# Warm-up work at the start, double-buffered weight-block sums, and a rescheduled hand-over from the output projection to the value product

A Trainium2 kernel in raw Bass, reviewed for correctness before it was run.

## The reference

~~~python
import math
import jax, jax.numpy as jnp
from jax import lax
import numpy as np
D_MODEL = 2048
BATCH = 1
SEQ = 512
DEPTH = 2
CHUNK = 64
Q_BLOCK = 2 * CHUNK
N_A = (DEPTH + 1) // 2
N_B = DEPTH - N_A
D_RNN = 5 * D_MODEL // 4
LRU_BLOCKS = 10
LRU_BW = D_RNN // LRU_BLOCKS
CONV_W = 4
LRU_C = 8.0
N_HEADS = 16
HEAD_DIM = 128
D_ATTN = N_HEADS * HEAD_DIM
EPS = 1e-6
kernel_name = "hawk_stickbreak_yoco_trunk"
def _rmsnorm(x, g):
    xf = x.astype(jnp.float32)
    y = xf * lax.rsqrt(jnp.mean(xf * xf, axis=-1, keepdims=True) + EPS)
    return (y * g.astype(jnp.float32)).astype(x.dtype)
def _causal_depthwise_conv(xb, w, b):
    kernel = w[:, None, :].astype(xb.dtype)
    y = lax.conv_general_dilated(
        xb, kernel, window_strides=(1,), padding=[(CONV_W - 1, 0)],
        dimension_numbers=("NWC", "WIO", "NWC"), feature_group_count=xb.shape[-1])
    return y + b.astype(xb.dtype)
def _block_diag(xb, w, b):
    bsz, s, _ = xb.shape
    xr = xb.reshape(bsz, s, LRU_BLOCKS, LRU_BW)
    y = jnp.einsum("bsnc,ncd->bsnd", xr, w.astype(xb.dtype)).reshape(bsz, s, D_RNN)
    return y + b.astype(xb.dtype)
def _rg_lru(xb, w_r, b_r, w_i, b_i, lam):
    r = jax.nn.sigmoid(_block_diag(xb, w_r, b_r).astype(jnp.float32))
    i = jax.nn.sigmoid(_block_diag(xb, w_i, b_i).astype(jnp.float32))
    log_a = -LRU_C * r * jax.nn.softplus(-lam.astype(jnp.float32))
    a = jnp.exp(log_a)
    mult = jnp.sqrt(jnp.maximum(-jnp.expm1(2.0 * log_a), 0.0))
    u = mult * (i * xb.astype(jnp.float32))
    def combine(left, right):
        a1, b1 = left
        a2, b2 = right
        return a1 * a2, a2 * b1 + b2
    _, h = lax.associative_scan(combine, (a, u), axis=1)
    return h.astype(xb.dtype)
def _stick_breaking_attention(q, k, v):
    bsz, s, h, dh = q.shape
    n_blocks = s // Q_BLOCK
    scale = 1.0 / math.sqrt(dh)
    qb = q.reshape(bsz, n_blocks, Q_BLOCK, h, dh).transpose(1, 0, 2, 3, 4)
    starts = jnp.arange(n_blocks, dtype=jnp.int32) * Q_BLOCK
    key_pos = jnp.arange(s, dtype=jnp.int32)
    def one_block(args):
        start, qblk = args
        z = jnp.einsum("bqhd,bkhd->bhqk", qblk, k).astype(jnp.float32) * scale
        q_pos = start + jnp.arange(Q_BLOCK, dtype=jnp.int32)
        causal = key_pos[None, :] < q_pos[:, None]
        log_keep = jnp.where(causal, jax.nn.log_sigmoid(-z), 0.0)
        later = lax.cumsum(log_keep, axis=3, reverse=True) - log_keep
        weights = jnp.where(causal, jnp.exp(jax.nn.log_sigmoid(z) + later), 0.0)
        return jnp.einsum("bhqk,bkhd->bqhd", weights.astype(v.dtype), v)
    out = lax.map(one_block, (starts, qb))
    return out.transpose(1, 0, 2, 3, 4).reshape(bsz, s, h, dh)
def setup_inputs(seed: int = 0) -> dict:
    key = jax.random.key(seed)
    ks = jax.random.split(key, 20)
    def nrm(k, shape, scale):
        return jax.random.normal(k, shape, jnp.float32) * scale
    x = nrm(ks[0], (BATCH, SEQ, D_MODEL), 1.0)
    a_norm = 1.0 + nrm(ks[1], (N_A, D_MODEL), 0.01)
    a_w_in = nrm(ks[2], (N_A, D_MODEL, 2 * D_RNN), D_MODEL ** -0.5)
    a_conv_w = nrm(ks[3], (N_A, CONV_W, D_RNN), CONV_W ** -0.5)
    a_conv_b = nrm(ks[4], (N_A, D_RNN), 0.01)
    a_w_r = nrm(ks[5], (N_A, LRU_BLOCKS, LRU_BW, LRU_BW), LRU_BW ** -0.5)
    a_b_r = nrm(ks[6], (N_A, D_RNN), 0.01)
    a_w_i = nrm(ks[7], (N_A, LRU_BLOCKS, LRU_BW, LRU_BW), LRU_BW ** -0.5)
    a_b_i = nrm(ks[8], (N_A, D_RNN), 0.01)
    u = jax.random.uniform(ks[9], (N_A, D_RNN), jnp.float32, minval=0.9, maxval=0.999)
    a_root = u ** (1.0 / LRU_C)
    a_lambda = jnp.log(a_root) - jnp.log1p(-a_root)
    a_w_out = nrm(ks[10], (N_A, D_RNN, D_MODEL), D_RNN ** -0.5)
    kv_norm = 1.0 + nrm(ks[11], (D_MODEL,), 0.01)
    w_kv = nrm(ks[12], (D_MODEL, 2 * D_ATTN), D_MODEL ** -0.5)
    b_norm = 1.0 + nrm(ks[13], (N_B, D_MODEL), 0.01)
    b_w_in = nrm(ks[14], (N_B, D_MODEL, 2 * D_ATTN), D_MODEL ** -0.5)
    b_w_out = nrm(ks[15], (N_B, D_ATTN, D_MODEL), D_ATTN ** -0.5)
    final_norm = 1.0 + nrm(ks[16], (D_MODEL,), 0.01)
    return {
        "x": x, "a_norm": a_norm, "a_w_in": a_w_in, "a_conv_w": a_conv_w,
        "a_conv_b": a_conv_b, "a_w_r": a_w_r, "a_b_r": a_b_r, "a_w_i": a_w_i,
        "a_b_i": a_b_i, "a_lambda": a_lambda, "a_w_out": a_w_out,
        "kv_norm": kv_norm, "w_kv": w_kv, "b_norm": b_norm, "b_w_in": b_w_in,
        "b_w_out": b_w_out, "final_norm": final_norm,
    }
def reference(x, a_norm, a_w_in, a_conv_w, a_conv_b, a_w_r, a_b_r, a_w_i, a_b_i,
              a_lambda, a_w_out, kv_norm, w_kv, b_norm, b_w_in, b_w_out, final_norm):
    bsz, s, _ = x.shape
    k = v = None
    for layer in range(DEPTH):
        if layer < N_A:
            h = _rmsnorm(x, a_norm[layer])
            proj = h @ a_w_in[layer].astype(x.dtype)
            xb, gate = proj[..., :D_RNN], proj[..., D_RNN:]
            xb = _causal_depthwise_conv(xb, a_conv_w[layer], a_conv_b[layer])
            y = _rg_lru(xb, a_w_r[layer], a_b_r[layer], a_w_i[layer], a_b_i[layer],
                        a_lambda[layer])
            x = x + (y * jax.nn.silu(gate)) @ a_w_out[layer].astype(x.dtype)
            if layer == N_A - 1:
                kv = _rmsnorm(x, kv_norm) @ w_kv.astype(x.dtype)
                k = kv[..., :D_ATTN].reshape(bsz, s, N_HEADS, HEAD_DIM)
                v = kv[..., D_ATTN:].reshape(bsz, s, N_HEADS, HEAD_DIM)
        else:
            lb = layer - N_A
            h = _rmsnorm(x, b_norm[lb])
            proj = h @ b_w_in[lb].astype(x.dtype)
            q = proj[..., :D_ATTN].reshape(bsz, s, N_HEADS, HEAD_DIM)
            gate = proj[..., D_ATTN:]
            o = _stick_breaking_attention(q, k, v).reshape(bsz, s, D_ATTN)
            x = x + (o * jax.nn.silu(gate)) @ b_w_out[lb].astype(x.dtype)
    return _rmsnorm(x, final_norm)
_drawn_inputs = setup_inputs
def setup_inputs(seed=0):
    import zlib
    import numpy as np
    out = dict(_drawn_inputs(seed))
    spreads = {}
    factors = {'a_norm': 8.0,
     'a_b_r': 8.0,
     'a_b_i': 8.0,
     'kv_norm': 8.0,
     'b_norm': 8.0,
     'final_norm': 5.808}
    for name, (base, spread) in spreads.items():
        noise = np.random.default_rng([zlib.crc32(name.encode()), seed]).standard_normal(out[name].shape)
        drawn = base * np.exp(spread * noise) if base else spread * noise
        out[name] = __import__('jax').numpy.asarray(drawn.astype(out[name].dtype))
    for name, factor in factors.items():
        out[name] = (out[name] * factor).astype(out[name].dtype)
    return out
~~~

## The kernel before

This version passed the check below.

Parts that the change does not touch are left out, as marked.

~~~python
from contextlib import ExitStack
import concourse.bass as bass
from concourse import mybir
F32 = mybir.dt.float32
F32R = mybir.dt.float32r
ACT = mybir.ActivationFunctionType
ALU = mybir.AluOpType
AX = mybir.AxisListType
P = 128
S = 512
D = 2048
R = 2560
KD = D // P
KR = R // P
TT = S // P
HEADS = 16
PAIRS = HEADS // 2
BLOCKS = 10
EPS = 1e-6
LRU_C = 8.0
SCALE = float(P) ** -0.5
RING = 4
AHEAD = 12
LOOK = AHEAD - RING
TURN = 10
# ... lines 26 to 31 left out
UEND = U4 + N4
C_CONV, C_CB, C_BR, C_BI, C_LAM, C_GKV, C_GB, C_GA = 0, 80, 100, 120, 140, 160, 176, 192
NC = 208
GAIN_ROWS, A_ROWS, B_ROWS = (C_GA, KD), (0, C_BI), (C_BI, C_GA - C_BI)
X_CHUNKS = (0, 2, 4, 8, 12, 16)
FULL_GROUPS, U_HALF, U_LAST = 3, 48, 56
Z_AT = {3: (4, 0), 2: (5, 0), 0: (5, 384), 1: (6, 0)}
WT_AT = {0: (4, 0), 1: (5, 0), 3: (5, 384), 2: (6, 0)}
W_OFF = {0: 0, 1: 128, 2: 384, 3: 768}
K_OFF = {0: 0, 1: 129, 2: 386, 3: 771}
WT_OFF = {0: 0, 1: 512, 3: 896, 2: 1024}
BANK_COLS = ((4, 0, 512), (5, 512, 512), (6, 1024, 256))
I_ORDER = (3, 2, 0, 1)
LINE_GAP = 64
V_STORE, V_LOAD = 9, 18
NEXT = {1: 2, 3: 4}
VG, VP = 2, KD // 2
NO = 7 * VP
VOPS = VG * NO
VRING, AHEAD_V = 6, 5
S1, S2, S3, S4 = range(4)
STAT_AT, SPREAD_AT = 42, 48
S2_HI_AT = {2: 4, 3: 5, 4: 7, 5: 9, 6: 11, 7: 13}
S3_HI_AT = {i: 8 + 2 * i for i in range(VP)}
S1_HI_AT = {i: 13 + 2 * i for i in range(VP)}
S4_HI_AT = {i: 30 + 3 * i for i in range(VP)}
T1, T2, T3, T4 = range(4)
T_IN, T_SUM, T_OUT = 16, 3, 24
def operand(q):
    g, o = divmod(q, NO)
    if o < 2 * VP:
        return g, o // 2, ("p1", "p6")[o % 2]
    if o < 4 * VP:
        return g, o // 2 - VP, ("p7", "p5")[o % 2]
    return g, (o - 4 * VP) // 3, ("p2", "p4", "p3")[(o - 4 * VP) % 3]
OPERAND = {operand(q): q for q in range(VOPS)}
LOG1P_TERMS = (1 / 17, 1 / 15, 1 / 13, 1 / 11, 1 / 9, 1 / 7, 1 / 5, 1 / 3)
def build(nc, x, a_norm, a_w_in, a_conv_w, a_conv_b, a_w_r, a_b_r, a_w_i, a_b_i, a_lambda, a_w_out,
          kv_norm, w_kv, b_norm, b_w_in, b_w_out, final_norm, out):
    with ExitStack() as ctx:
        def sb(name, shape, dt=F32, scope=ctx):
            return scope.enter_context(nc.sbuf_tensor(name, shape, dt))
        def gap(name, size, scope=ctx):
            sb(name, [P, size // 4], F32, scope)
        def sem(name):
            return ctx.enter_context(nc.semaphore(name))
# ... lines 78 to 88 left out
        gap("after_small", LINE_GAP)
        rb = sb("rb", [P, S])
        stage = sb("stage", [P, RING, 512])
        w_hi = sb("w_hi", [P, RING, 512], F32R)
        w_lo = sb("w_lo", [P, RING, 512], F32R)
        x_hi = sb("x_hi", [P, KD, S], F32R)
        x_lo = sb("x_lo", [P, KD, S], F32R)
        with ExitStack() as mem_s:
            s_lo = sb("s_lo", [P, 4, VP, 256], F32R, mem_s)
            s2_hi = sb("s2_hi", [P, 2, 256], F32R, mem_s)
        with ExitStack() as mem_r:
            s_raw = sb("s_raw", [P, 4, VP, 256], F32, mem_r)
        with ExitStack() as mem0:
            xraw = sb("xraw", [P, TT, D], F32, mem0)
            rows_a = sb("rows_a", [P, P], F32, mem0)
            rows_b = sb("rows_b", [P, P], F32, mem0)
            rows_g = sb("rows_g", [P, P], F32, mem0)
        with ExitStack() as mem1:
            xc_hi = sb("xc_hi", [P, 2, S], F32R, mem1)
# ... lines 108 to 114 left out
        with ExitStack() as mem12:
            gap("below_y", 38 * 1024, mem12)
            with ExitStack() as mem_y:
                y_hi = sb("y_hi", [P, KR, S], F32R, mem_y)
                y_lo = sb("y_lo", [P, KR, S], F32R, mem_y)
                with ExitStack() as mem2:
                    x1 = sb("x1", [P, 2, S], F32, mem2)
                    sq = sb("sq", [P, 2, S], F32, mem2)
                    acc = sb("acc", [P, S], F32, mem2)
            with ExitStack() as mem_b:
                gap("below_b_raw", 2 * (2 * KR - 4) * 1024, mem_b)
                b_raw = sb("b_raw", [P, 4, 512], F32, mem_b)
            with ExitStack() as mem_v:
                v_f = sb("v_f", [P, TT, 1024], F32, mem_v)
                s_hi = sb("s_hi", [P, 4 * VP - 2, 256], F32R, mem_v)
                v_whi = sb("v_whi", [P, VRING - RING, 512], F32R, mem_v)
                v_wlo = sb("v_wlo", [P, VRING - RING, 512], F32R, mem_v)
                v_stage = sb("v_stage", [P, VRING - RING, 512], F32, mem_v)
        u2 = x1
        with ExitStack() as mem34:
            o_hi = sb("o_hi", [P, HEADS, S], F32R, mem34)
            o_lo = sb("o_lo", [P, HEADS, S], F32R, mem34)
            x1_f = sb("x1_f", [P, 4, S], F32, mem34)
            with ExitStack() as mem3:
                q_hi = sb("q_hi", [P, 2, S], F32R, mem3)
                q_lo = sb("q_lo", [P, 2, S], F32R, mem3)
                k_hi = sb("k_hi", [P, 2, S], F32R, mem3)
                k_lo = sb("k_lo", [P, 2, S], F32R, mem3)
                v_hi = sb("v_hi", [P, TT, 2 * P], F32R, mem3)
# ... lines 144 to 157 left out
        ps = [ctx.enter_context(nc.psum_tensor(f"ps{b}", [P, S], F32)) for b in range(8)]
# ... lines 159 to 206 left out
        g_taken = sem("g_taken")
        g_sig = sem("g_sig")
        sg_ready = sem("sg_ready")
        qk_f = sem("qk_f")
        qk_hi_ready = sem("qk_hi_ready")
        qk_lo_ready = sem("qk_lo_ready")
        s_step = sem("s_step")
        s_hi_ready = [sem(f"s{n + 1}_hi_ready") for n in range(4)]
        s_lo_ready = [sem(f"s{n + 1}_lo_ready") for n in range(4)]
        b_in = sem("b_in")
        t_made = sem("t_made")
        t_out = sem("t_out")
        op_full = [sem(f"op_full{n}") for n in range(VRING)]
        op_hi = sem("op_hi")
        op_lo = sem("op_lo")
        op_used = sem("op_used")
        p6_taken = sem("p6_taken")
        u2_ready = sem("u2_ready")
        u3_ready = sem("u3_ready")
        c22_ready = sem("c22_ready")
        c11_taken = sem("c11_taken")
# ... lines 228 to 263 left out
        def bank3(half, j):
            return 2 * ((3 * half + j // 8) % 2)
        def ahead(phase, n, last, q):
            u = q + AHEAD
            if u < n or not last:
                return phase, u % n, u
            return NEXT[phase], u - n, u
        def s_high(which, i):
            if which == S2:
                return s2_hi[:, i, :] if i < 2 else s_hi[:, i - 2, :]
            return s_hi[:, VP - 2 + VP * (S1, S3, S4).index(which) + i, :]
        def v_staged(q):
            slot = q % VRING
            return stage[:, slot, :] if slot < RING else v_stage[:, slot - RING, :]
        def v_weights(q):
            slot = q % VRING
            return ((w_hi[:, slot, :], w_lo[:, slot, :]) if slot < RING else
                    (v_whi[:, slot - RING, :], v_wlo[:, slot - RING, :]))
        def kv_gain(k):
            return cT[:, C_GKV + k:C_GKV + k + 1]
        t_scratch = nc.dram_tensor("t_scratch", (4, VP * P, VG * 512), F32).ap()
        v_scratch = nc.dram_tensor("v_scratch", (S, D), F32).ap().rearrange("(t p) n -> p t n", p=P)
        block = ctx.enter_context(nc.Block())
        @block.sync
        def _(sp):
            def load(src, j, first, u):
                if not first:
                    sp.wait_ge(lo_ready, u - RING + 1)
                dst = stage[:, j % RING, :]
                if src.shape[0] == 2 * P:
                    dst = dst.rearrange("p (k c) -> p k c", k=2)
                    src = src.rearrange("(k p) c -> p k c", p=P)
                sp.dma_start(dst, src).then_inc(stage_full[j % RING], 16)
            def at(col, width=256):
                return bass.ds(col if isinstance(col, int) else sp.snap(col), width)
# ... lines 299 to 304 left out
            def src3(p, j):
                w, half = ((b_w_in[0], 0), (w_kv, 0), (b_w_in[0], 1))[j // 8]
                w = w.rearrange("r (n c) -> n r c", c=256)
                return w[at(p + half * PAIRS, 1), 256 * (j % 8):256 * (j % 8) + 256, :].rearrange("n r c -> (n r) c")
            def rows_of(dst, first, src, signal):
                sp.dma_start(dst[first:first + src.shape[0], :], src).then_inc(signal, 16)
            def load_x(c):
                a, b = P * X_CHUNKS[c], P * X_CHUNKS[c + 1]
# ... lines 313 to 321 left out
                load(src1(0, c), c, True, c)
            load_x(4)
            for dst, first, src in ((rows_a, 0, a_conv_w.rearrange("a k (t p) -> (a k t) p", p=P)),
                                    (rows_a, 80, by_tile(a_conv_b)), (rows_a, 100, by_tile(a_b_r)),
                                    (rows_b, 0, by_tile(a_b_i)), (rows_b, 20, by_tile(a_lambda)),
                                    (rows_b, C_GKV - C_BI, kv_norm.rearrange("(t p) -> t p", p=P)),
                                    (rows_b, C_GB - C_BI, by_tile(b_norm))):
                rows_of(dst, first, src, rows_in)
            def blocks_in(it, c):
                if not isinstance(it, int) or 4 * it + c:
                    sp.wait_ge(t_out, it * 256 + 64 * c)
                rows = w_kv.rearrange("(n r) c -> n r c", r=4 * P)
                for n, (odd, half) in enumerate(((0, 0), (0, 1), (1, 1), (1, 0))):
                    row, col = P * (2 * (c // 2) + odd), D + 1024 * (c % 2) + 512 * half
                    src = rows[at(it, 1), row:row + P, col:col + 512].rearrange("n r c -> (n r) c")
                    sp.dma_start(b_raw[:, n, :], src).then_inc(b_in, 16)
            def sums_out(it, c):
                sp.wait_ge(t_made, it * 20 + (5 * c + 5))
                for n, which in ((1, T1), (2, T2), (0, T3), (3, T4)):
                    dst = t_scratch[which].rearrange("(n r) c -> n r c", r=2 * P)
                    dst = dst[at(it, 1), P * (c // 2):P * (c // 2) + P, 512 * (c % 2):512 * (c % 2) + 512]
                    sp.dma_start(dst.rearrange("n r c -> (n r) c"), b_raw[:, n, :]).then_inc(t_out, 16)
            def block_sums(it, j, first=False, last=False):
                for c in range(4):
                    for at_j, step in ((T_OUT, sums_out), (T_IN, blocks_in)):
                        n, e = divmod(9 * c + at_j, N1)
                        if e == j and not (first and n) and not (last and not n):
                            step(it - n if isinstance(it, int) or n == 0 else sp.snap(it - n), c)
            for j in range(RING, N1):
                load(src1(j // 18, j), j, False, U1 + j)
                block_sums(0, j, first=True)
            with sp.Fori(1, B1 - 1) as it:
                for j in range(N1):
                    load(src1(it * 2 + j // 18, j), j, False, it * N1 + (U1 + j))
                    block_sums(it, j)
# ... lines 357 to 364 left out
            V_STORES = ([(t, 0) for t in (0, 1)] + [(t, 1) for t in (2, 3)] + [(t, 0) for t in (2, 3)]
# ... lines 366 to 374 left out
            def operand_load(q):
                g, i, name = operand(q)
                slot = q % VRING
                if q >= VRING:
                    sp.wait_ge(op_lo, q - VRING + 1)
                elif slot < RING:
                    sp.wait_ge(lo_ready, U3 - RING + slot + 1)
                else:
                    sp.wait_ge(w_used, U3)
                if q == 0:
                    sp.wait_ge(t_out, 16 * 4 * VP * VG)
                if name in ("p1", "p2", "p3"):
                    odd, half = {"p1": (0, 0), "p2": (1, 0), "p3": (1, 1)}[name]
                    row, col = P * (2 * i + odd), D + 1024 * g + 512 * half
                    src = w_kv[row:row + P, col:col + 512]
                else:
                    src = t_scratch[{"p5": T1, "p6": T2, "p7": T3, "p4": T4}[name]]
                    src = src[P * i:P * i + P, 512 * g:512 * g + 512]
                sp.dma_start(v_staged(q), src).then_inc(op_full[slot], 16)
            def v_load(p):
                sp.dma_start(f(v_lo[:, :, :]), v_scratch[:, :, at(p * (2 * P), 2 * P)]).then_inc(v_in, 16)
# ... lines 396 to 399 left out
            for j in range(N3):
                if j < RING:
                    sp.wait_ge(op_lo, VOPS - RING + j + 1)
                load(src3(0, j), j, False, U3 + j)
                if j == V_STORE:
                    v_store(1)
                if j == V_LOAD:
                    sp.wait_ge(v_stored, 16 * 8 * VG)
                    v_load(0)
            with sp.Fori(1, PAIRS) as it:
# ... lines 410 to 431 left out
                    sp.dma_start(o_v[t, :, c:c + D // 2], x2[:, t, c:c + D // 2]).then_inc(stored, 16)
            sp.wait_ge(stored, 16 * 2 * TT)
        @block.tensor
        def _(pe):
            def product(dst, a_hi, a_lo, b_hi, b_lo, start, stop, check=True):
                for n, (a, b) in enumerate(((a_hi, b_hi), (a_hi, b_lo), (a_lo, b_hi))):
                    mm = pe.matmul(dst, a, b, start=start and n == 0, stop=stop and n == 2,
                                   skip_group_check=not check)
                return mm
            def unit_t(j, u, bank, m_hi, m_lo, k0, k_end):
                pe.wait_ge(lo_ready, u + 1)
                s = j % RING
                for kk in range(2):
                    for m in range(2):
                        c = 256 * kk + P * m
                        mm = product(ps[bank + m][:, :], w_hi[:, s, c:c + P], w_lo[:, s, c:c + P],
                                     m_hi[:, k0 + kk, :], m_lo[:, k0 + kk, :],
                                     k0 + kk == 0, k0 + kk == k_end - 1)
                mm.then_inc(w_used, 1)
            def turn_rows(rows, piece):
                c, n = piece
                return pe.transpose(ps[3][:, c:c + n], rows[0:n, :], ident[0:n, 0:n])
            def turn_x(k0):
                if k0 in X_CHUNKS:
                    pe.wait_ge(x_in[X_CHUNKS.index(k0)], 16)
                for k in (k0, k0 + 1):
                    if k >= 4:
                        pe.wait_ge(x_lo_ready, k - 3)
                    for t in range(TT):
                        mm = pe.transpose(ps[4 + k % 4][:, P * t:P * t + P], xraw[:, t, P * k:P * k + P],
                                          ident[:, :])
                    mm.then_inc(x_turned, 1)
            def spread(nth, bank):
                pe.wait_ge(diag_ready, nth)
                pe.matmul(bank[:, :], ones[:, :], diag[:, :, :].rearrange("p t n -> p (t n)"),
                          start=True, stop=True).then_inc(rs_spread, 1)
            def unit1(it, j):
                u = it * N1 + (U1 + j)
                b, jj = j // 18, j % 18
                if jj < 16:
                    unit_t(j, u, 2 * (jj // 8), x_hi, x_lo, 2 * (jj % 8), KD)
                else:
                    if jj == 16:
                        pe.wait_ge(xc_lo_ready, it * 4 + (2 * b + 2))
                    unit_t(j, u, 4 + 2 * (jj - 16), xc_hi, xc_lo, 0, 2)
            pe.wait_ge(id_made, 3)
            pe.wait_ge(gain_in, 16)
            turn_rows(rows_g, GAIN_ROWS).then_inc(rows_turned, 1)
            turn_x(0)
            for j in range(8):
                if j < 7:
                    turn_x(2 * j + 2)
                if j == 3:
                    pe.wait_ge(table_ready, 1)
                    pe.wait_ge(rows_in, 16 * 7)
                    turn_rows(rows_a, A_ROWS)
                    turn_rows(rows_b, B_ROWS).then_inc(rows_turned, 1)
                pe.wait_ge(x_lo_ready, 2 * j + 2)
                unit1(0, j)
            for j in range(8, TURN):
# ... lines 492 to 504 left out
            V_LEFT = {"p1": (x_hi, x_lo, 0, 0, (2, 3)), "p2": (x_hi, x_lo, 1, 0, (2, 3)),
                      "p4": (x_hi, x_lo, 1, 256, (4, 5))}
            V_SUM = {"p6": (S2, (0, 1)), "p7": (S3, (4, 5)), "p5": (S1, (6, 7)), "p3": (S4, (6, 7))}
            def value_product(q):
# ... lines 509 to 514 left out
                if name == "p2" and i == 0:
                    pe.wait_ge(u2_ready, 2 * g + 2)
                    pe.wait_ge(x1_lo_ready, KD)
                if name == "p6" and g and i == 0:
                    pe.wait_ge(rb_ready, 2)
# ... lines 520 to 527 left out
                if name in V_SUM and g == 0:
                    pe.wait_ge(s_lo_ready[V_SUM[name][0]], i + 1)
                pe.wait_ge(op_lo, q + 1)
                hi_w, lo_w = v_weights(q)
                for t in range(2):
# ... lines 533 to 616 left out
            def unit4(j):
# ... lines 618 to 627 left out
                for kk in range(heads):
                    for t in range(TT):
# ... lines 630 to 635 left out
                        mm = product(ps[4 * (c % 2) + t][:, 0:w], o_hi[:, k + kk, P * t:P * t + P],
                                     o_lo[:, k + kk, P * t:P * t + P], w_hi[:, s, w * kk:w * kk + w],
                                     w_lo[:, s, w * kk:w * kk + w], False, k + kk == KD - 1, check=False)
                mm.then_inc(w_used, 1)
            def last_columns():
                pe.wait_ge(x1_f_ready, KD)
                for t in range(TT):
                    add_x1(ps[t], t, KD - 2, 2)
                    for j in range(8):
# ... lines 645 to 647 left out
                        for kk in range(2):
                            k, c = 2 * j + kk, 256 * kk
                            mm = product(ps[t][:, 0:256], o_hi[:, k, P * t:P * t + P], o_lo[:, k, P * t:P * t + P],
                                         hi_w[:, j % 4, c:c + 256], lo_w[:, j % 4, c:c + 256],
                                         False, k == KD - 1, check=False)
                    mm.then_inc(tile_done, 1)
            pair_rest(B3 - 1, 0, lambda j: proj3(B3 - 1, 1, j))
            pair_rest(B3 - 1, 1, unit4)
# ... lines 656 to 659 left out
        def _(act):
# ... lines 661 to 669 left out
            def hi(phase, j, u):
                act.wait_ge(stage_full[u % RING], 16 * (u // RING + 1))
                if u >= RING:
                    act.wait_ge(w_used, u - RING + 1)
                split_hi(phase, j, u % RING)
            def hi_at(phase, n, base, it, last, q):
                ph, j, off = ahead(phase, n, last, q)
                slot = off % RING
                first = base + off - slot
                act.wait_ge(stage_full[slot], it * (4 * n) + (4 * first + 16))
                act.wait_ge(w_used, it * n + (base + off - RING + 1))
                split_hi(ph, j, slot)
            def x_parts(a, b):
                for k in range(a, b):
                    act.wait_ge(x_turned, k + 1)
                    nc.scalar.copy(x_hi[:, k, :], ps[4 + k % 4][:, :]).then_inc(x_hi_ready, 1)
            act.wait_ge(table_ready, 1)
            hi(1, 0, U1)
            for j in range(8):
                x_parts(2 * j, 2 * j + 2)
                if j:
                    hi(1, j, U1 + j)
                if j == 7:
                    hi(1, 8, U1 + 8)
                if j == 4:
                    act.wait_ge(lam_exp, 1)
# ... lines 696 to 705 left out
            def work1(it, pos):
# ... lines 707 to 716 left out
                if pos in range(18, 26) or pos in range(36, 44):
# ... lines 718 to 720 left out
                    if rel == 0:
                        act.wait_ge(w_used, it * N1 + (U1 + 18 * b + 18))
                        for m in range(2):
                            act.wait_ge(gate_ready, it * 4 + (2 * b + m + 1))
# ... lines 725 to 785 left out
            def take_p6(g):
                act.wait_ge(op_used, NO * g + 2 * VP)
                act.wait_ge(s_step, 4 * VP)
                act.wait_ge(sq_ready, KD)
                for t in range(2):
                    nc.scalar.copy(u2[:, t, :], ps[t][:, :]).then_inc(p6_taken, 1)
# ... lines 792 to 799 left out
            def scale(t, h):
                one = v_f[:, t, 512 * h:512 * h + 512]
                return nc.scalar.activation(one, one, ACT.Identity, scale=rs_tok[:, t:t + 1]).then_inc(v_taken, 1)
            def scale_c22(g):
                act.wait_ge(c11_taken, 2 * g + 2)
# ... lines 805 to 831 left out
                        scale_c22(g - 1)
                    if o == 7:
                        scale_c21(g - 1)
                    if o == 9:
                        scale_c12(g - 1)
            def body2(it, last):
                for q in range(N2):
                    if not last or q + AHEAD < N2:
                        hi_at(2, N2, U2, it, last, q)
                    if last and q in (2, 3):
                        sum_hi(S2, q - 2)
                    if last and LOOK <= q < LOOK + 4:
                        value_step(q - LOOK)
                    work2(it, q + LOOK)
                    if last and q == LOOK + 4:
                        value_step(4)
                    if last and q == LOOK + 5:
                        value_step(5)
                        value_step(6)
            with act.Fori(0, B2 - 1) as it:
# ... lines 852 to 867 left out
            def sticks(it, half, h, tiles):
                for i in tiles:
                    bank, c = Z_AT[i]
                    n = P * (i + 1)
                    act.wait_ge(z_ready, it * 12 + (6 * half + 3 * h + bank - 3))
                    nc.scalar.activation(keep[:, K_OFF[i]:K_OFF[i] + n], ps[bank][:, c:c + n], ACT.Sigmoid,
                                         scale=-SCALE).then_inc(sig_ready, 1)
                    nc.scalar.activation(wgt[:, W_OFF[i]:W_OFF[i] + n], ps[bank][:, c:c + n], ACT.Sigmoid,
                                         scale=SCALE).then_inc(sig_ready, 1)
            def turned_hi(it, half, h):
                for n, (bank, a, w) in enumerate(BANK_COLS):
                    act.wait_ge(wt_turned, it * 12 + (6 * half + 3 * h + n + 1))
                    nc.scalar.copy(wt_hi[:, a:a + w], ps[bank][:, 0:w]).then_inc(wt_hi_ready, 1)
            def out_hi(it, half, h):
                act.wait_ge(o_f, it * 4 + (2 * half + h + 1))
                nc.scalar.copy(o_hi[:, bass.ds(it * 4 + (2 * half + h), 1), :],
                               kf[:, h:h + 1, :]).then_inc(o_hi_ready, 1)
            def work3(it, half, pos):
                for at, (dst, c) in ((8, (q_hi, 0)), (15, (k_hi, 2))):
                    if pos == at:
                        for m in range(2):
                            act.wait_ge(qk_f, it * 8 + (4 * half + c + m + 1))
                            nc.scalar.copy(dst[:, m, :], kf[:, m, :]).then_inc(qk_hi_ready, 1)
                if pos == 20:
                    act.wait_ge(v_in, it * 32 + (16 * half + 16))
# ... lines 893 to 949 left out
        def _(dve):
# ... lines 951 to 1087 left out
                                                         ALU.mult, ALU.add).then_inc(h_ready, 1)
                    if rel == 23:
                        for m in range(2):
                            dve.wait_ge(h_ready, t0 + (m + 1))
                            nc.vector.tensor_tensor(gate[:, m, :], rbuf[:, m, :], gate[:, m, :],
                                                    ALU.mult).then_inc(y_ready, 1)
            def block_sum(it, c, n):
                even = cT[:, bass.ds(it * 4 + (C_GKV + 2 * (c // 2)), 1)]
                odd = cT[:, bass.ds(it * 4 + (C_GKV + 2 * (c // 2) + 1), 1)]
                b11, b12, b22, b21 = (b_raw[:, e, :] for e in range(4))
                if n == 0:
                    dve.wait_ge(b_in, it * 256 + (64 * c + 64))
                    ins = nc.vector.tensor_tensor(b12, b11, b12, ALU.subtract)
                elif n == 1:
                    ins = nc.vector.tensor_scalar(b22, b22, odd, None, ALU.mult)
                else:
                    dve.wait_ge(t_made, it * 20 + (5 * c + n))
                    out, left, gain, op, right = ((b22, b12, even, ALU.add, b22), (b11, b11, even, ALU.subtract, b22),
                                                  (b21, b21, odd, ALU.subtract, b22))[n - 2]
                    ins = nc.vector.scalar_tensor_tensor(out, left, gain, right, ALU.mult, op)
                ins.then_inc(t_made, 1)
            def body1(it, last):
                for q in range(N1):
                    lo_at(1, N1, U1, it, last, q)
                    if not last and T_SUM <= q % 9 < T_SUM + 5:
                        block_sum(it, q // 9, q % 9 - T_SUM)
                    work1(it, q + LOOK)
            take_rb(1, ps[4])
            dve.wait_ge(y_lo_ready, 1)
            with dve.Fori(0, B1 - 1) as it:
                body1(it, False)
            body1(B1 - 1, True)
            def work2(it, pos):
                for b in range(2):
                    if pos == 10 * b + 10:
                        dve.wait_ge(w_used, it * N2 + (U2 + 10 * b + 10))
                        dve.wait_ge(acc_step, it * 4 + (2 * b + 2))
                        for part in range(2):
# ... lines 1126 to 1142 left out
            def operand_lo(q):
# ... lines 1144 to 1150 left out
                else:
                    ins = nc.vector.tensor_tensor(lo_w, v_staged(q), f(hi_w), ALU.subtract)
                ins.then_inc(op_lo, 1)
            def sum_lo(which, i):
                dve.wait_ge(s_hi_ready[which], i + 1)
                nc.vector.tensor_tensor(s_lo[:, which, i, :], s_raw[:, which, i, :], f(s_high(which, i)),
                                        ALU.subtract).then_inc(s_lo_ready[which], 1)
            def make_u2(g):
                for t in range(2):
# ... lines 1160 to 1204 left out
                    dve.wait_ge(stat_ready, 1)
                    rsqrt(ps[0][:, 0:TT], small[:, 0, :], small[:, 1, :], small[:, 2, :], rs_tok[:, :], 2)
                    diagonals()
                if q == SPREAD_AT + AHEAD_V + 2:
                    take_rb(2, ps[1])
            def body2(it, last):
                for q in range(N2):
                    if not last or q + AHEAD < N2:
                        lo_at(2, N2, U2, it, last, q)
                    if last and q in (3, 4):
                        sum_lo(S2, q - 3)
                    if last and LOOK <= q < LOOK + 4:
                        value_step(q - LOOK)
                    work2(it, q + LOOK)
                    if last and q == LOOK + 4:
                        value_step(4)
                    if last and q == LOOK + 5:
                        value_step(5)
                        value_step(6)
            with dve.Fori(0, B2 - 1) as it:
                body2(it, False)
            body2(B2 - 1, True)
            for q in range(7, VOPS):
                value_step(q)
            for j in range(AHEAD):
                lo(3, j, j % RING, U3 + j)
                if j == 2:
                    make_c21(VG - 1)
                if j == 3:
                    make_c12(VG - 1)
            dve.wait_ge(mask_made, 3)
            def sticks(it, half, h, tiles):
                for i in tiles:
                    n, idx = P * (i + 1), I_ORDER.index(i)
# ... lines 1239 to 1259 left out
            def take_gate(it, half):
                dve.wait_ge(w_used, it * (2 * N3) + (U3 + N3 * half + 24))
                for m in range(2):
                    nc.vector.tensor_tensor(sg[:, m, :], ps[bank3(half, 16) + m][:, :], rb[:, :],
                                            ALU.mult).then_inc(g_taken, 1)
            def work3(it, half, pos):
                for at, c in ((8, 0), (15, 2)):
                    if pos == at:
                        bank = bank3(half, 4 * c)
                        dve.wait_ge(w_used, it * (2 * N3) + (U3 + N3 * half + 4 * c + 8))
                        if c == 0:
                            dve.wait_ge(o_lo_ready, it * 4 + (2 * half + 1))
# ... lines 1272 to 1336 left out
        def _(pool):
            nc.gpsimd.memset(ident[:, :], 0.0).then_inc(id_made, 1)
            nc.gpsimd.memset(ones[:, :], 1.0).then_inc(id_made, 1)
            pool.wait_ge(id_made, 2)
            nc.gpsimd.affine_select(out=ident[:, :], in_=ident[:, :], compare_op=ALU.not_equal, fill=1.0, base=0,
                                    pattern=[[-1, P]], channel_multiplier=1).then_inc(id_made, 1)
            pool.wait_ge(diag_ready, 1)
            nc.gpsimd.memset(xbp[:, :, 0:3], 0.0).then_inc(y_lo_ready, 1)
            with pool.Fori(0, BLOCKS) as n:
                for m in range(2):
                    pool.wait_ge(xc_hi_ready, n * 2 + (m + 1))
                    nc.gpsimd.tensor_tensor(xc_lo[:, m, :], xc[:, m, :], f(xc_hi[:, m, :]),
                                            ALU.subtract).then_inc(xc_lo_ready, 1)
                for m in range(2):
                    pool.wait_ge(ri_ready, n * 4 + (m + 3))
                    nc.gpsimd.tensor_tensor(ib[:, m, :], ib[:, m, :], xc[:, m, :], ALU.mult).then_inc(ix_ready, 1)
                for m in range(2):
                    pool.wait_ge(y_hi_ready, n * 2 + (m + 1))
                    nc.gpsimd.tensor_tensor(y_lo[:, bass.ds(n * 2 + m, 1), :], gate[:, m:m + 1, :],
                                            f(y_hi[:, bass.ds(n * 2 + m, 1), :]),
# ... lines 1357 to 1359 left out
            def token_sums(n):
# ... lines 1361 to 1367 left out
                for nth, (which, lhs, rhs, op) in enumerate(((S1, half(x_even, 1), half(x_odd, 1), ALU.add),
# ... lines 1369 to 1371 left out
                    if which == S1:
                        pool.wait_ge(res_step, n * 4 + 4)
                    if which in (S2, S4):
                        pool.wait_ge(s_step, n * 4 + nth)
                    nc.gpsimd.tensor_tensor(one_sum(which), lhs, rhs, op).then_inc(s_step, 1)
            def squares(n):
                for m in range(2):
                    pool.wait_ge(sq_ready, n * 2 + (m + 1))
                    pool.wait_ge(acc_step, n * 2 + (m + 2))
                    nc.gpsimd.tensor_tensor(acc[:, :], acc[:, :], sq[:, m, :], ALU.add).then_inc(acc_step, 1)
            with pool.Fori(0, VP - 1) as n:
                token_sums(n)
                squares(n)
            token_sums(VP - 1)
            squares(VP - 1)
            pool.wait_ge(op_used, VOPS)
            pool.wait_ge(c12_ready, 2 * VG)
            def below_diagonal(block, fill):
                return nc.gpsimd.affine_select(out=block, in_=block, compare_op=ALU.is_gt, fill=fill, base=0,
                                               pattern=[[-1, P]], channel_multiplier=1)
            def x1_parts(c):
                if c:
                    pool.wait_ge(x1_f_used, c)
                for n in range(4):
                    nc.gpsimd.tensor_tensor(x1_f[:, n, :], f(x_hi[:, 4 * c + n, :]), f(x_lo[:, 4 * c + n, :]),
# ... lines 1397 to 1399 left out
            nc.gpsimd.memset(seen[:, :], 1.0).then_inc(mask_made, 1)
            pool.wait_ge(mask_made, 2)
            below_diagonal(masked[:, S - P:S], 1.0)
            below_diagonal(seen[:, :], 0.0).then_inc(mask_made, 1)
            pool.wait_ge(mask_made, 3)
            x1_parts(0)
            with pool.Fori(0, PAIRS) as p:
                for dst, src, c in ((q_lo, q_hi, 0), (k_lo, k_hi, 2)):
                    for m in range(2):
                        pool.wait_ge(qk_hi_ready, p * 4 + (c + m + 1))
                        nc.gpsimd.tensor_tensor(dst[:, m, :], kf[:, m, :], f(src[:, m, :]),
                                                ALU.subtract).then_inc(qk_lo_ready, 1)
                for h in range(2):
                    for idx, i in enumerate(I_ORDER):
                        pool.wait_ge(sig_ready, p * 16 + (8 * h + 2 * idx + 2))
                        diagonal = wgt[:, W_OFF[i] + P * i:W_OFF[i] + P * i + P]
                        nc.gpsimd.tensor_tensor(diagonal, diagonal, seen[:, :], ALU.mult).then_inc(wgt_masked, 1)
                for h in range(2):
                    pool.wait_ge(o_hi_ready, p * 2 + (h + 1))
                    nc.gpsimd.tensor_tensor(o_lo[:, bass.ds(p * 2 + h, 1), :], kf[:, h:h + 1, :],
                                            f(o_hi[:, bass.ds(p * 2 + h, 1), :]),
# ... lines 1421 to 1423 left out
_INS = ["x", "a_norm", "a_w_in", "a_conv_w", "a_conv_b", "a_w_r", "a_b_r", "a_w_i", "a_b_i", "a_lambda",
        "a_w_out", "kv_norm", "w_kv", "b_norm", "b_w_in", "b_w_out", "final_norm"]
def kernel(**inputs):
# ... lines 1427 to 1433 left out
    for name in _INS:
        a = _np.ascontiguousarray(inputs[name])
        arrays[f"in_{name}"] = a
        args.append(nc.dram_tensor(f"in_{name}", a.shape, _mybir.dt.from_np(a.dtype), kind="ExternalInput").ap())
    args.append(nc.dram_tensor("out_0", (1, S, D), f32, kind="ExternalOutput").ap())
# ... lines 1439 to 1442 left out
~~~

## The change

The change fills idle time at three places. PE runs throw-away matmuls and ACT one throw-away activation while the first loads arrive, and the first weight unit is split so that it can start after one x tile. The weight-block sums alternate between two buffers with their own semaphores, so a load no longer waits for the previous block's store. At the end of the output projection six of the eight S2 splits move earlier into memory outside y, while DVE's last low part and the Pool's last sums move later, off the critical path.

~~~diff
--- before.py
+++ after.py
@@ -50,14 +50,15 @@
 VOPS = VG * NO
 VRING, AHEAD_V = 6, 5
 S1, S2, S3, S4 = range(4)
 STAT_AT, SPREAD_AT = 42, 48
-S2_HI_AT = {2: 4, 3: 5, 4: 7, 5: 9, 6: 11, 7: 13}
-S3_HI_AT = {i: 8 + 2 * i for i in range(VP)}
+S2_HI_AT = {6: 10, 7: 12}
+S3_HI_AT = {i: 8 + 2 * i if i else 9 for i in range(VP)}
 S1_HI_AT = {i: 13 + 2 * i for i in range(VP)}
 S4_HI_AT = {i: 30 + 3 * i for i in range(VP)}
 T1, T2, T3, T4 = range(4)
-T_IN, T_SUM, T_OUT = 16, 3, 24
+T_IN, T_OUT = (16, 25, 34, 43), (24, 33, 42, 51)
+T_SUM = {3: (0,), 4: (1,), 5: (2,), 6: (3,), 7: (4,), 12: (5,), 13: (6,), 14: (7,), 15: (8,), 16: (9,)}
 def operand(q):
     g, o = divmod(q, NO)
     if o < 2 * VP:
         return g, o // 2, ("p1", "p6")[o % 2]
@@ -94,9 +95,9 @@
         x_hi = sb("x_hi", [P, KD, S], F32R)
         x_lo = sb("x_lo", [P, KD, S], F32R)
         with ExitStack() as mem_s:
             s_lo = sb("s_lo", [P, 4, VP, 256], F32R, mem_s)
-            s2_hi = sb("s2_hi", [P, 2, 256], F32R, mem_s)
+            s2_hi = sb("s2_hi", [P, 6, 256], F32R, mem_s)
         with ExitStack() as mem_r:
             s_raw = sb("s_raw", [P, 4, VP, 256], F32, mem_r)
         with ExitStack() as mem0:
             xraw = sb("xraw", [P, TT, D], F32, mem0)
@@ -121,17 +122,20 @@
                     x1 = sb("x1", [P, 2, S], F32, mem2)
                     sq = sb("sq", [P, 2, S], F32, mem2)
                     acc = sb("acc", [P, S], F32, mem2)
             with ExitStack() as mem_b:
-                gap("below_b_raw", 2 * (2 * KR - 4) * 1024, mem_b)
-                b_raw = sb("b_raw", [P, 4, 512], F32, mem_b)
+                gap("below_b_raw0", 2 * (KR - 4) * 1024, mem_b)
+                b_raw0 = sb("b_raw0", [P, 4, 512], F32, mem_b)
+                gap("below_b_raw1", 2 * (KR - 4) * 1024, mem_b)
+                b_raw1 = sb("b_raw1", [P, 4, 512], F32, mem_b)
             with ExitStack() as mem_v:
                 v_f = sb("v_f", [P, TT, 1024], F32, mem_v)
-                s_hi = sb("s_hi", [P, 4 * VP - 2, 256], F32R, mem_v)
+                s_hi = sb("s_hi", [P, 4 * VP - 6, 256], F32R, mem_v)
                 v_whi = sb("v_whi", [P, VRING - RING, 512], F32R, mem_v)
                 v_wlo = sb("v_wlo", [P, VRING - RING, 512], F32R, mem_v)
                 v_stage = sb("v_stage", [P, VRING - RING, 512], F32, mem_v)
         u2 = x1
+        b_raw = b_raw0, b_raw1
         with ExitStack() as mem34:
             o_hi = sb("o_hi", [P, HEADS, S], F32R, mem34)
             o_lo = sb("o_lo", [P, HEADS, S], F32R, mem34)
             x1_f = sb("x1_f", [P, 4, S], F32, mem34)
@@ -212,11 +216,11 @@
         qk_lo_ready = sem("qk_lo_ready")
         s_step = sem("s_step")
         s_hi_ready = [sem(f"s{n + 1}_hi_ready") for n in range(4)]
         s_lo_ready = [sem(f"s{n + 1}_lo_ready") for n in range(4)]
-        b_in = sem("b_in")
+        b_in = [sem(f"b_in{n}") for n in range(2)]
         t_made = sem("t_made")
-        t_out = sem("t_out")
+        t_out = [sem(f"t_out{n}") for n in range(2)]
         op_full = [sem(f"op_full{n}") for n in range(VRING)]
         op_hi = sem("op_hi")
         op_lo = sem("op_lo")
         op_used = sem("op_used")
@@ -269,10 +273,10 @@
                 return phase, u % n, u
             return NEXT[phase], u - n, u
         def s_high(which, i):
             if which == S2:
-                return s2_hi[:, i, :] if i < 2 else s_hi[:, i - 2, :]
-            return s_hi[:, VP - 2 + VP * (S1, S3, S4).index(which) + i, :]
+                return s2_hi[:, i, :] if i < 6 else s_hi[:, i - 6, :]
+            return s_hi[:, VP - 6 + VP * (S1, S3, S4).index(which) + i, :]
         def v_staged(q):
             slot = q % VRING
             return stage[:, slot, :] if slot < RING else v_stage[:, slot - RING, :]
         def v_weights(q):
@@ -327,25 +331,25 @@
                                     (rows_b, C_GKV - C_BI, kv_norm.rearrange("(t p) -> t p", p=P)),
                                     (rows_b, C_GB - C_BI, by_tile(b_norm))):
                 rows_of(dst, first, src, rows_in)
             def blocks_in(it, c):
-                if not isinstance(it, int) or 4 * it + c:
-                    sp.wait_ge(t_out, it * 256 + 64 * c)
+                if not isinstance(it, int) or 2 * it + c // 2:
+                    sp.wait_ge(t_out[c % 2], it * 128 + 64 * (c // 2))
                 rows = w_kv.rearrange("(n r) c -> n r c", r=4 * P)
                 for n, (odd, half) in enumerate(((0, 0), (0, 1), (1, 1), (1, 0))):
                     row, col = P * (2 * (c // 2) + odd), D + 1024 * (c % 2) + 512 * half
                     src = rows[at(it, 1), row:row + P, col:col + 512].rearrange("n r c -> (n r) c")
-                    sp.dma_start(b_raw[:, n, :], src).then_inc(b_in, 16)
+                    sp.dma_start(b_raw[c % 2][:, n, :], src).then_inc(b_in[c % 2], 16)
             def sums_out(it, c):
                 sp.wait_ge(t_made, it * 20 + (5 * c + 5))
                 for n, which in ((1, T1), (2, T2), (0, T3), (3, T4)):
                     dst = t_scratch[which].rearrange("(n r) c -> n r c", r=2 * P)
                     dst = dst[at(it, 1), P * (c // 2):P * (c // 2) + P, 512 * (c % 2):512 * (c % 2) + 512]
-                    sp.dma_start(dst.rearrange("n r c -> (n r) c"), b_raw[:, n, :]).then_inc(t_out, 16)
+                    sp.dma_start(dst.rearrange("n r c -> (n r) c"), b_raw[c % 2][:, n, :]).then_inc(t_out[c % 2], 16)
             def block_sums(it, j, first=False, last=False):
                 for c in range(4):
                     for at_j, step in ((T_OUT, sums_out), (T_IN, blocks_in)):
-                        n, e = divmod(9 * c + at_j, N1)
+                        n, e = divmod(at_j[c], N1)
                         if e == j and not (first and n) and not (last and not n):
                             step(it - n if isinstance(it, int) or n == 0 else sp.snap(it - n), c)
             for j in range(RING, N1):
                 load(src1(j // 18, j), j, False, U1 + j)
@@ -381,9 +385,10 @@
                     sp.wait_ge(lo_ready, U3 - RING + slot + 1)
                 else:
                     sp.wait_ge(w_used, U3)
                 if q == 0:
-                    sp.wait_ge(t_out, 16 * 4 * VP * VG)
+                    sp.wait_ge(t_out[0], 16 * 4 * VP)
+                    sp.wait_ge(t_out[1], 16 * 4 * VP)
                 if name in ("p1", "p2", "p3"):
                     odd, half = {"p1": (0, 0), "p2": (1, 0), "p3": (1, 1)}[name]
                     row, col = P * (2 * i + odd), D + 1024 * g + 512 * half
                     src = w_kv[row:row + P, col:col + 512]
@@ -437,18 +442,19 @@
                 for n, (a, b) in enumerate(((a_hi, b_hi), (a_hi, b_lo), (a_lo, b_hi))):
                     mm = pe.matmul(dst, a, b, start=start and n == 0, stop=stop and n == 2,
                                    skip_group_check=not check)
                 return mm
-            def unit_t(j, u, bank, m_hi, m_lo, k0, k_end):
+            def unit_t(j, u, bank, m_hi, m_lo, k0, k_end, part=(0, 1)):
                 pe.wait_ge(lo_ready, u + 1)
                 s = j % RING
-                for kk in range(2):
+                for kk in part:
                     for m in range(2):
                         c = 256 * kk + P * m
                         mm = product(ps[bank + m][:, :], w_hi[:, s, c:c + P], w_lo[:, s, c:c + P],
                                      m_hi[:, k0 + kk, :], m_lo[:, k0 + kk, :],
                                      k0 + kk == 0, k0 + kk == k_end - 1)
-                mm.then_inc(w_used, 1)
+                if part[-1] == 1:
+                    mm.then_inc(w_used, 1)
             def turn_rows(rows, piece):
                 c, n = piece
                 return pe.transpose(ps[3][:, c:c + n], rows[0:n, :], ident[0:n, 0:n])
             def turn_x(k0):
@@ -473,13 +479,25 @@
                 else:
                     if jj == 16:
                         pe.wait_ge(xc_lo_ready, it * 4 + (2 * b + 2))
                     unit_t(j, u, 4 + 2 * (jj - 16), xc_hi, xc_lo, 0, 2)
+            def spin(times):
+                for _ in range(times):
+                    pe.matmul(ps[2][:, 0:P], ones[:, :], ones[:, :], start=True, stop=True)
+            pe.wait_ge(id_made, 2)
+            spin(4)
             pe.wait_ge(id_made, 3)
             pe.wait_ge(gain_in, 16)
             turn_rows(rows_g, GAIN_ROWS).then_inc(rows_turned, 1)
+            spin(5)
             turn_x(0)
-            for j in range(8):
+            spin(3)
+            pe.wait_ge(x_lo_ready, 1)
+            unit_t(0, U1, 0, x_hi, x_lo, 0, KD, (0,))
+            turn_x(2)
+            pe.wait_ge(x_lo_ready, 2)
+            unit_t(0, U1, 0, x_hi, x_lo, 0, KD, (1,))
+            for j in range(1, 8):
                 if j < 7:
                     turn_x(2 * j + 2)
                 if j == 3:
                     pe.wait_ge(table_ready, 1)
@@ -682,8 +700,10 @@
             def x_parts(a, b):
                 for k in range(a, b):
                     act.wait_ge(x_turned, k + 1)
                     nc.scalar.copy(x_hi[:, k, :], ps[4 + k % 4][:, :]).then_inc(x_hi_ready, 1)
+            act.wait_ge(id_made, 2)
+            nc.scalar.activation(rb[:, 0:P], ones[:, :], ACT.Identity)
             act.wait_ge(table_ready, 1)
             hi(1, 0, U1)
             for j in range(8):
                 x_parts(2 * j, 2 * j + 2)
@@ -837,10 +857,10 @@
             def body2(it, last):
                 for q in range(N2):
                     if not last or q + AHEAD < N2:
                         hi_at(2, N2, U2, it, last, q)
-                    if last and q in (2, 3):
-                        sum_hi(S2, q - 2)
+                    if last and q < 6:
+                        sum_hi(S2, q)
                     if last and LOOK <= q < LOOK + 4:
                         value_step(q - LOOK)
                     work2(it, q + LOOK)
                     if last and q == LOOK + 4:
@@ -1093,11 +1113,11 @@
                                                     ALU.mult).then_inc(y_ready, 1)
             def block_sum(it, c, n):
                 even = cT[:, bass.ds(it * 4 + (C_GKV + 2 * (c // 2)), 1)]
                 odd = cT[:, bass.ds(it * 4 + (C_GKV + 2 * (c // 2) + 1), 1)]
-                b11, b12, b22, b21 = (b_raw[:, e, :] for e in range(4))
+                b11, b12, b22, b21 = (b_raw[c % 2][:, e, :] for e in range(4))
                 if n == 0:
-                    dve.wait_ge(b_in, it * 256 + (64 * c + 64))
+                    dve.wait_ge(b_in[c % 2], it * 128 + (64 * (c // 2) + 64))
                     ins = nc.vector.tensor_tensor(b12, b11, b12, ALU.subtract)
                 elif n == 1:
                     ins = nc.vector.tensor_scalar(b22, b22, odd, None, ALU.mult)
                 else:
@@ -1108,10 +1128,11 @@
                 ins.then_inc(t_made, 1)
             def body1(it, last):
                 for q in range(N1):
                     lo_at(1, N1, U1, it, last, q)
-                    if not last and T_SUM <= q % 9 < T_SUM + 5:
-                        block_sum(it, q // 9, q % 9 - T_SUM)
+                    if not last and q % 18 in T_SUM:
+                        for n in T_SUM[q % 18]:
+                            block_sum(it, 2 * (q // 18) + n // 5, n % 5)
                     work1(it, q + LOOK)
             take_rb(1, ps[4])
             dve.wait_ge(y_lo_ready, 1)
             with dve.Fori(0, B1 - 1) as it:
@@ -1210,13 +1231,14 @@
             def body2(it, last):
                 for q in range(N2):
                     if not last or q + AHEAD < N2:
                         lo_at(2, N2, U2, it, last, q)
-                    if last and q in (3, 4):
-                        sum_lo(S2, q - 3)
+                    if last and 1 <= q < 7:
+                        sum_lo(S2, q - 1)
                     if last and LOOK <= q < LOOK + 4:
                         value_step(q - LOOK)
-                    work2(it, q + LOOK)
+                    if not last or q + LOOK != 22:
+                        work2(it, q + LOOK)
                     if last and q == LOOK + 4:
                         value_step(4)
                     if last and q == LOOK + 5:
                         value_step(5)
@@ -1225,8 +1247,10 @@
                 body2(it, False)
             body2(B2 - 1, True)
             for q in range(7, VOPS):
                 value_step(q)
+                if q == 9:
+                    work2(B2 - 1, 22)
             for j in range(AHEAD):
                 lo(3, j, j % RING, U3 + j)
                 if j == 2:
                     make_c21(VG - 1)
@@ -1381,9 +1405,11 @@
                     nc.gpsimd.tensor_tensor(acc[:, :], acc[:, :], sq[:, m, :], ALU.add).then_inc(acc_step, 1)
             with pool.Fori(0, VP - 1) as n:
                 token_sums(n)
                 squares(n)
+            pool.wait_ge(op_lo, 9)
             token_sums(VP - 1)
+            pool.wait_ge(op_lo, 4 * VP)
             squares(VP - 1)
             pool.wait_ge(op_used, VOPS)
             pool.wait_ge(c12_ready, 2 * VG)
             def below_diagonal(block, fill):
~~~

## The check

The check is the build for the chip, then a run in the instruction-level simulator with its race detector on. The run must end, and the outputs must be finite and agree with the reference within bounds. The ways it can end:

A. it passes
B. a data race: two accesses to the same memory (SBUF, PSUM or DRAM) that nothing orders, a PSUM bank conflict among them
C. a semaphore race: a wait that different increments can meet, or an increment or clear that is not ordered with a wait and can change what the wait sees
D. deadlock or hang: instructions wait on each other for ever, whether the build finds the cycle, the simulator stops, or the run times out
E. NaN or inf turns up in an output or on the way
F. wrong values: finite, but they differ from the reference by more than the check allows
G. a read of memory that was never written or still holds another tile's data, or an access out of bounds
H. the build refuses the kernel: no space, an operand or instruction that the hardware rules do not allow, or a check of the builder such as low-precision accumulation
I. the chip stops the program with an error

## The review, before the run

**Block sums, `b_raw0` and `b_raw1`.**
- `T_IN`, `T_OUT` and `T_SUM` unfold to the old positions: 16+9c, 24+9c, and q = 3..7, 12..16, 21..25, 30..34. Only the buffers and semaphores differ.
- Each semaphore gains 4 × 16 = 64 per use, two uses per trip. `blocks_in` waits for `it * 128 + 64 * (c // 2)`, exactly the earlier uses of that buffer. DVE waits for 64 more on `b_in`.
- The skip `2 * it + c // 2` removes the wait only for the first use of each buffer.
- Over four trips each `t_out` reaches 512, which equals `16 * 4 * VP`.
- A load for c+2 is issued only after the stores for c have landed, so no wait can be met by another block's increments.

**Aliasing with y.**
- `b_raw0` lies 32–40 KiB into y (`y_hi` tiles 16–19). `b_raw1` lies at 72–80 KiB (`y_lo` tiles 16–19), as before.
- Those tiles are first written in the last phase-1 trip, from about q = 15.
- The last store from `b_raw0` is issued at j = 6 of that trip. By q = 15, ACT has waited for loads queued well after it.
- The shown code has no `t_out` wait before the y write. The old kernel's final store at j = 15 relied on the same queue order, with less slack.

**SBUF map.**
- `s_lo` (32 KiB) plus `s2_hi` (6 KiB) ends exactly at the 38 KiB `below_y` gap.
- `s_high` indexes `s2_hi` 0–5 and `s_hi` 0–25, which matches 4·VP − 6 = 26.
- The new 34–38 KiB bytes alias no phase-1 buffer. The later `o_lo` writes follow `pool.wait_ge(op_used, VOPS)`.
- `v_whi`, `v_wlo` and `v_stage` move down 4 KiB. They stay inside dead y, behind `sp.wait_ge(w_used, U3)`.

**S2 order.**
- ACT makes entries 0–5 at q = 0..5 of the last trip and DVE follows at q = 1..6. Entry 5 needs `token_sums(5)`, whose residual was done in the previous trip.
- Entries 6 and 7 come at value steps 10 and 12. The p6 products use them at q = 13 and 15.

**Pool gates and the moved `work2(B2 - 1, 22)`.**
- `op_lo` reaches 9 after DVE's `value_step(8)`. That needs three products, which use only early tiles and S2 entry 0.
- `token_sums(7)` then feeds ACT's step 12, so there is no cycle.
- `op_lo` reaching 32 needs only 26 products done. PE asks for the statistic only at `STAT_AT` = 42.
- `work2(…, 22)` runs after `value_step(9)`, which needs four products. The first p1 on tile 14 is q = 14, and the `x1_lo_ready` ≥ KD wait is at q = 32.
- `u2` overwrites `x1` only after `op_used` ≥ 16, `s_step` ≥ 32 and `sq_ready` ≥ 16. DVE issues `operand_lo(15)` after the moved work, so its reads of `x1` come first.
- A hidden PE wait for all sixteen low parts before q = 4 would deadlock. The separate KD wait at p2 argues against one.

**Start.**
- `spin` writes only `ps[2]`, in closed groups. Unit j = 8 overwrites that bank with start=True.
- `ones` is complete at `id_made` ≥ 2.
- In the split unit, part (0,) starts the groups and part (1,) increments `w_used` once. `turn_x(2)` goes to banks 6 and 7. x tiles 0 and 1 and weight unit 0 do not need tiles 2 and 3.
- ACT's dummy write to `rb[:, 0:P]` has no increment. Later ACT completions that DVE waits on cover it before `take_rb(1, ps[4])`.

**Numerics.** Products, order of accumulation and split formulas are unchanged.

**Least trusted place.** The delayed `work2(B2 - 1, 22)` together with the two Pool gates deserves least trust, because part of the value schedule is not shown. The dummy write to `rb` comes second, if phase 0 uses `rb` as scratch.

Chances: A 77%, B 8%, C 2%, D 7%, E 1%, F 2%, G 1%, H 1%, I 1%.

Forecast: A

## The result

The version passed the check. It also gave the right result on a Trainium2 chip.

## Why

The run passed with the race detector on, so no fault showed in the orderings below. Some rest on lines that are left out. The slips named are not run.

**Two block buffers.** The load, sum and store positions are the old ones written out: 16 + 9c becomes (16, 25, 34, 43) and 24 + 9c becomes (24, 33, 42, 51). Each semaphore gains 64 per use and 128 per trip.
- The wait `sp.wait_ge(t_out[c % 2], it * 128 + 64 * (c // 2))` asks for exactly the earlier uses of that buffer.
- DVE's `it * 128 + (64 * (c // 2) + 64)` asks for one load more.
- Four trips end at 512, which equals `16 * 4 * VP`.
- Keeping the old multiplier 256 would have asked from trip 1 for increments that never come.

**The buffers over y.** `b_raw0` covers `y_hi` tiles 16–19 and `b_raw1` covers `y_lo` tiles 16–19.
- These tiles belong to the last of five phase-1 trips. In that trip the stores for c = 2 and c = 3 are issued at j = 6 and j = 15.
- By q = 15 the low part of unit 27 needs load 27, issued later on the same SP queue.
- No semaphore wait on the stores guards y. `t_out` is now a list, so any other wait on it would appear in the diff.
- A gap four tiles smaller for `b_raw0` would have put it on tiles 12–15, which are written a trip earlier.

**S2 parts in `s2_hi`.** `s_lo` takes 32 KiB and six entries take 6 KiB, which fills `gap("below_y", 38 * 1024, mem12)` exactly. The early parts therefore never touch y, which PE still reads. Entry 5 needs only sums whose residual came in the previous trip. A seventh entry would have overlapped y.

**Pool gates.** `pool.wait_ge(op_lo, 9)` stands after the loop that ends with `squares(6)`.
- In that loop `acc_step` reaches 16, counting from the 2 that the first wait asks for.
- DVE's wait at position 20 of the last trip is 3·4 + 2 + 2 = 16, so DVE gets past it without `squares(7)`.
- Had the gate stood before `squares(6)`, Pool would wait for DVE's later value steps while DVE waited for Pool.
- `pool.wait_ge(op_lo, 4 * VP)` opens after 32 low parts. The ring of six needs 26 products for that, and the statistic is placed at 42.

**Moved `work2(B2 - 1, 22)`.** It stands after `value_step(9)`, whose ring slot needs products 0–3. The first p1 on tile 14 is q = 14. The overwrite of `x1` through `u2` needs `op_used` at 16. That needs `op_lo` at 16, which DVE raises after the moved work.

**Start.** `pe.wait_ge(id_made, 2)` covers both memsets; a wait for 1 could have read `ones` unwritten. `spin` uses `ps[2]`, which unit 8 restarts. The split unit leaves its groups in `ps[0]` and `ps[1]` open while `turn_x(2)` writes banks 6 and 7. The condition `if part[-1] == 1` raises `w_used` once. A second increment would have put every weight-reuse wait one unit early.

**Not settled.** Left-out lines hold the exact writes of `y_hi`, the first waits in `value_product`, and the phase-0 users of `rb`. No run removes one of the new gates, so nothing shows whether each is needed, nor how much time the change saves.

## On a chip

A simulator pass leaves open whether a DMA store has really finished reading `b_raw0` or `b_raw1` before y overwrites them, because only later loads on the same queue stand between. The Trainium skill, page "DMA: Bandwidth & Descriptors", says that within one queue of one engine a later descriptor's completion guarantees that earlier ones have finished reading, though not writing. The guarantee is per engine, so it covers a store only on the engines that the later load also uses. This use needs only the reading side; the chip run agreed, but one right result does not exclude a rare timing.

## The review in hindsight

The forecast of A was right. The deciding step was the gate analysis: "`token_sums(7)` then feeds ACT's step 12, so there is no cycle", together with the count for `value_step(9)`, "which needs four products". Those numbers rule out the cycles they trace; the accumulator wait named below was not among them. It also unfolded the block positions and found them unchanged, so only buffers and semaphores were left to check.

Two steps were thinner than they needed to be. On y it said "The shown code has no `t_out` wait before the y write" and then leaned on queue order. The diff settles the first point for all the code, since `t_out` became a list. Queue order can serve here because y needs only the stores' reads of SBUF to be finished, and the review did not separate finished reading from finished writing.

It also did not check DVE's `acc_step` wait at position 20 of the last trip against the Pool gate. The sum, 16 on both sides, shows that `squares(6)` is enough and belongs in the argument.

## What to carry to other kernels

When one buffer with one counter becomes two, recompute every wait as uses per buffer per trip times the increment, and check the final total as well as the first skip. When work on one engine is delayed behind another engine's progress, count how far that engine can get without the delayed work, including older waits such as an accumulator step. When a DMA store's source is reused with only queue order between, ask whether the hazard needs the earlier transfer's reads or its writes to be finished, because a later descriptor's completion by itself guarantees the reads and not the writes, and engine by engine; check too that the later transfer runs on every DMA engine that the earlier one used.
